# A change to a kernel

A Trainium2 kernel in Tile. Each change is traced through the code before it is run; then its result is given, and at the end why.

## The inputs

From the reference program:

~~~python
D_MODEL = 1024
BATCH = 1
SEQ = 1024
DEPTH = 2
N_MIXERS = 2
HEAD_DIM = 64
N_Q_HEADS = D_MODEL // HEAD_DIM
N_KV_HEADS = N_Q_HEADS // 4
GROUP = N_Q_HEADS // N_KV_HEADS
Q_DIM = N_Q_HEADS * HEAD_DIM
KV_DIM = N_KV_HEADS * HEAD_DIM
QKV_DIM = Q_DIM + 2 * KV_DIM
WINDOW = 128
BLOCK = 128
ROT_DIM = HEAD_DIM // 4
ROPE_THETA = 500000.0
NEG_INF = -1e30
HGRN_DK = 128
HGRN_HEADS = D_MODEL // HGRN_DK
HGRN_DV = D_MODEL // HGRN_HEADS
CHUNK = 64
D_FF = 4 * D_MODEL
NORM_EPS = 1e-5
N_ATTN_LAYERS = (DEPTH + N_MIXERS - 1) // N_MIXERS
N_HGRN_LAYERS = DEPTH // N_MIXERS
kernel_name = "hybrid_swa_sink_hgrn2_sqrelu"
_drawn_inputs = setup_inputs
def setup_inputs(seed: int = 0) -> dict:
    key = jax.random.key(seed)
    ks = jax.random.split(key, 16)
    f32 = jnp.float32
    def nrm(k, shape, scale):
        return jax.random.normal(k, shape, f32) * scale
    x = jax.random.normal(ks[0], (BATCH, SEQ, D_MODEL), f32)
    positions = jnp.broadcast_to(jnp.arange(SEQ, dtype=jnp.int32)[None, :], (BATCH, SEQ))
    return {
        "x": x,
        "positions": positions,
        "mix_norm": 1.0 + nrm(ks[1], (DEPTH, D_MODEL), 0.02),
        "mlp_norm": 1.0 + nrm(ks[2], (DEPTH, D_MODEL), 0.02),
        "final_norm": 1.0 + nrm(ks[3], (D_MODEL,), 0.02),
        "attn_w_qkv": nrm(ks[4], (N_ATTN_LAYERS, D_MODEL, QKV_DIM), D_MODEL ** -0.5),
        "attn_b_qkv": nrm(ks[5], (N_ATTN_LAYERS, QKV_DIM), 0.02),
        "attn_sinks": nrm(ks[6], (N_ATTN_LAYERS, N_Q_HEADS), 0.5),
        "attn_w_o": nrm(ks[7], (N_ATTN_LAYERS, Q_DIM, D_MODEL), Q_DIM ** -0.5),
        "hgrn_w_in": nrm(ks[8], (N_HGRN_LAYERS, D_MODEL, 4 * D_MODEL), D_MODEL ** -0.5),
        "hgrn_g_norm": 1.0 + nrm(ks[9], (N_HGRN_LAYERS, HGRN_HEADS * HGRN_DV), 0.02),
        "hgrn_w_o": nrm(ks[10], (N_HGRN_LAYERS, HGRN_HEADS * HGRN_DV, D_MODEL), D_MODEL ** -0.5),
        "hgrn_lower_bounds": nrm(ks[11], (DEPTH, HGRN_HEADS * HGRN_DK), 0.1),
        "mlp_w_up": nrm(ks[12], (DEPTH, D_MODEL, D_FF), D_MODEL ** -0.5),
        "mlp_w_down": nrm(ks[13], (DEPTH, D_FF, D_MODEL), D_FF ** -0.5),
    }
def setup_inputs(seed=0):
    import zlib
    import numpy as np
    out = dict(_drawn_inputs(seed))
    spreads = {}
    factors = {'mix_norm': 4.24,
     'final_norm': 8.943,
     'attn_sinks': 37.87,
     'hgrn_g_norm': 22.663,
     'hgrn_lower_bounds': 8.0,
     'mlp_norm': 5.717}
    for name, (base, spread) in spreads.items():
        noise = np.random.default_rng([zlib.crc32(name.encode()), seed]).standard_normal(out[name].shape)
        drawn = base * np.exp(spread * noise) if base else spread * noise
        out[name] = __import__('jax').numpy.asarray(drawn.astype(out[name].dtype))
    for name, factor in factors.items():
        out[name] = (out[name] * factor).astype(out[name].dtype)
    return out
~~~

## The kernel

This version passes the check below. Parts that the changes do not touch are left out, as marked.

~~~python
import heapq
from contextlib import ExitStack
import numpy as np
import concourse.bass as bass
import concourse.tile as tile
from concourse import mybir
from concourse.masks import make_identity
F32 = mybir.dt.float32
F32R = mybir.dt.float32r
I32 = mybir.dt.int32
AF = mybir.ActivationFunctionType
ALU = mybir.AluOpType
AX = mybir.AxisListType
P = 128
T = 1024
D = 1024
KT = D // P
NH = 2
TH = T // NH
# ... lines 20 to 22 left out
N_PAR = 6 * KT
NHQ = 16
NG = 4
HD = 64
# ... lines 27 to 34 left out
BUFS = {"a": 60, "t": 18, "m": 6, "sm": 8, "wr": 6, "wh": 5, "wl": 5, "p": 4, "q": 4}
# ... lines 36 to 42 left out
    def __init__(self, buf, steps=(), part=None):
        self.buf, self.steps, self.part = buf, steps, part
# ... lines 45 to 50 left out
    def bitcast(self, dt):
        return self._then("bitcast", (dt,), {})
# ... lines 53 to 69 left out
        self.freed, self.previous, self.read = 0.0, None, {}
# ... lines 71 to 94 left out
class Op:
    __slots__ = ("ways", "tail", "bufs", "first", "before", "after", "banks", "table", "rank", "form", "index",
                 "wait", "ready", "engine", "begin", "end", "late", "then")
# ... lines 98 to 111 left out
TABLES = {AF.Sqrt: "sqrt", AF.Sin: "sin", AF.Exp: "exp", AF.Tanh: "exp"}
# ... lines 113 to 121 left out
HK = KT // 2
# ... lines 123 to 125 left out
class Schedule:
# ... lines 127 to 130 left out
    def add(self, ways, outs, ins, tail=0.0, form=None, table=None):
        op = Op()
        op.ways, op.tail, op.form, op.table, op.index = ways, tail, form, table, len(self.ops)
        lead = self.lead
        if any(isinstance(v, View) and v.buf.tag == "p" for v in ins):
            lead = max(lead, EVACUATE)
        op.late = None
        at = len(self.ops) if self.group is None else self.group
        op.rank, op.after, op.first = (at - lead, len(self.ops)), [], []
        before, bufs = set(), {}
        for views, writes in ((ins, False), (outs, True)):
            for v in views:
                if isinstance(v, View):
                    bufs[v.buf] = None
                    before.update(v.buf.conflicts(v.part, writes))
        for views, writes in ((ins, False), (outs, True)):
            for v in views:
                if isinstance(v, View):
                    v.buf.note(op, v.part, writes)
        before.discard(op)
        op.bufs, op.before = list(bufs), list(before)
        op.banks = [v.buf for v in ins if isinstance(v, View) and v.buf.tag in "pq"]
        for b in op.bufs:
            if b.uses == 0:
                op.first.append(b)
                self.tags.setdefault((id(b.pool), b.tag), []).append(b)
            b.uses += 1
            b.users.append(op)
        for o in before:
            o.after.append(op)
        self.ops.append(op)
# ... lines 162 to 267 left out
    def backward(self, done):
        end = max(op.end for op in done)
        place, heaps, free_at = {}, {e: [] for e in ENGINES}, dict.fromkeys(ENGINES, end)
        for k, op in enumerate(done):
            place[op], op.then, op.wait, op.late = k, [], 0, end
# ... lines 273 to 289 left out
        def push(op):
            heapq.heappush(heaps[op.engine], (-op.late, -place[op], op))
# ... lines 292 to 294 left out
        while any(heaps.values()):
            e = max((e for e in ENGINES if heaps[e]), key=lambda e: min(free_at[e], heaps[e][0][2].late - heaps[e][0][2].tail))
            _, _, op = heapq.heappop(heaps[e])
            op.late = min(free_at[e], op.late - op.tail) - op.ways[e][1]
            if e == "PE":
                op.late = min(op.late, op.begin)
            free_at[e] = op.late
            for o, gap in behind[op]:
                o.late = min(o.late, op.late - gap)
# ... lines 304 to 306 left out
        for op in done:
            if op.engine != "PE":
                op.rank = (op.late, op.index)
# ... lines 310 to 329 left out
class Net:
    def __init__(self, ctx, tc, io):
        self.nc, self.io = tc.nc, io
        self.s = Schedule()
        self.n = 0
        self.x = None
        self.pool = ctx.enter_context(tc.tile_pool(name="sb", bufs=1))
        self.pp = ctx.enter_context(tc.tile_pool(name="ps", bufs=1, space=bass.MemoryType.PSUM))
        self.dram = ctx.enter_context(tc.tile_pool(name="dr", bufs=1, space=bass.MemoryType.DRAM))
        nc = self.nc
        self.par = self.const((P, N_PAR))
        self.ones = self.const((P, P))
        self.memset(self.ones, 1.0)
        self.mean = self.const((P, 1))
        self.memset(self.mean, 1.0 / D)
        self.eps = self.const((P, 1))
        self.memset(self.eps, EPS)
        zero = self.t(F32, (P, P))
        self.memset(zero, 0.0)
        self.warm(zero)
        self.ident = self.const((P, P))
        self.square = [self.const((P, BPH)) for _ in range(NH)]
        self.op("Pool", nc.gpsimd.affine_select, [self.ident], [zero], 300,
                self.ident, zero, [[-1, P]], ALU.not_equal, 1.0, base=0, channel_multiplier=1)
    def warm(self, zero, n=WARM, tag="p", cost=430.0):
        ps = self.psum(tag)
# ... lines 356 to 360 left out
    def const(self, shape, dt=F32):
        return self.tile(f"c{self.n}", 1, shape, dt)
    def a(self, dt=F32, shape=(P, TH)):
        return self.tile("a", BUFS["a"], shape, dt)
    def t(self, dt=F32, shape=(P, TH), tag="t"):
        return self.tile(tag, BUFS[tag], shape, dt)
    def psum(self, tag="p"):
        return self.tile(tag, BUFS[tag], (P, TH), F32, self.pp)
    def op(self, engine, fn, outs, ins, cost, *args, tail=0.0, form=None, table=None, **kw):
        self.s.add({engine: self.call(fn, *args, **kw) + (cost,)}, outs, ins, tail, form, table)
# ... lines 371 to 374 left out
    def keep(self, v):
        d = self.tile(f"d{self.n}", 1, (P, TH), F32, self.dram)
        self.dma(d, v, 4 * P * TH)
        return d
    def dma(self, out, in_, nbytes, least=450.0, late=0.0):
        tail = LOAD if isinstance(out, View) and out.buf.tag[0] != "d" else STORE
        self.op("SP", self.nc.sync.dma_start, [out], [in_], max(least, nbytes / 320.0), out, in_, tail=tail + late)
    def dma_add(self, out, y):
        self.op("Pool", self.nc.gpsimd.dma_start, [out], [out, y], 900.0, out, y, accum_op=ALU.add, tail=SUM)
    def dma_sum(self, out, x, *more):
        self.dma(out, x, 4 * P * TH)
        for y in more:
            self.dma_add(out, y)
    def memset(self, out, value, e="DVE", late=()):
        self.op(e, self.engine(e).memset, [out], list(late), 300, out, value)
    def engine(self, e):
        return self.nc.gpsimd if e == "Pool" else self.nc.vector
    def act(self, out, in_, func, n=TH, bias=None, scale=1.0, accum=None, more=0.0):
        kw, cost = {}, (52 if in_.buf.tag in "pq" else 94) + n * 0.834 + more
        if bias is not None:
            kw["bias"] = bias
            cost += 95
        if not isinstance(scale, float):
            cost += 95
        if accum is not None:
            kw["accum_out"] = accum
            cost += 95
        self.op("ACT", self.nc.scalar.activation, [out] + [accum] * (accum is not None), [in_, bias, scale], cost,
                out, in_, func, scale=scale, table=TABLES.get(func), **kw)
    def copy(self, out, in_, n=TH, engines=("ACT",), psum=True, more=0.0):
        ways = {"ACT": self.call(self.nc.scalar.copy, out, in_) + ((52 if psum else 94) + n * 0.834 + more,)}
        ways["DVE"] = self.call(self.nc.vector.tensor_copy, out, in_) + (70 + n * (1.04 if psum else 0.52),)
        self.s.add({e: ways[e] for e in engines}, [out], [in_])
    def tt(self, e, out, x, y, alu, n=TH, more=0.0):
        cost = {"DVE": 70 + n * 1.04 + more, "Pool": 147 + n * 2.105}
        engines = ("DVE",) if e == "any" else (e,)
        ways = {e: self.call(self.engine(e).tensor_tensor, out, x, y, alu) + (cost[e],) for e in engines}
        self.s.add(ways, [out], [x, y])
    def stt(self, out, x, scalar, y, op0, op1, n=TH, more=0.0):
        self.op("DVE", self.nc.vector.scalar_tensor_tensor, [out], [x, scalar, y], 70 + n * 1.04 + more + 60 * isinstance(scalar, View),
                out, x, scalar, y, op0, op1)
    def ts(self, e, out, x, s1, s2, op0, op1=None, n=TH, psum=False):
        cost = 68 + n * (1.04 if psum else 0.52) if e == "DVE" else 176 + n * 3.33
        cost += 60 * (isinstance(s1, View) and e == "DVE")
        rest = () if op1 is None else (op1,)
        self.op(e, self.engine(e).tensor_scalar, [out], [x, s1, s2], cost, out, x, s1, s2, op0, *rest)
    def mm(self, out, lhsT, rhs, start, stop, n=TH, rate=1.0, form="whole", late=(), **kw):
        cost = FULL.get(n, n / 2.25 + 4) if rate == 1.0 else n * rate / 2.4 + 4
        self.op("PE", self.nc.tensor.matmul, [out], [lhsT, rhs, *late], cost, out, lhsT, rhs, start=start, stop=stop, form=form, **kw)
# ... lines 424 to 428 left out
    def transpose(self, out, in_):
        self.op("PE", self.nc.tensor.transpose, [out], [in_, self.ident], 109, out, in_, self.ident, form="whole")
    def gain(self, which, kt):
        return self.par[:, which * KT + kt : which * KT + kt + 1]
    def raw(self, src):
        r = self.tile("wr", BUFS["wr"], (P, TH), F32)
        self.dma(r, src, 4 * P * TH)
        return r
    def weight_split(self, z, first=0, engines=("ACT",), parts=False):
        hi, lo = (self.tile(tag, BUFS[tag], (P, TH), F32R) for tag in ("wh", "wl"))
        c, n = slice(first, TH), TH - first
        if parts:
            for i, part in enumerate(PAIR):
                self.copy(hi[:, part].only(i), z[:, part], TH // 2, engines[i : i + 1], False)
        else:
            self.copy(hi[:, c], z[:, c], n, engines, False)
        self.tt("any", lo[:, c], z[:, c], hi[:, c].bitcast(F32), ALU.subtract, n)
        return hi, lo
# ... lines 447 to 451 left out
    def blocks(self, w):
        return [(hi[:, c : c + P], lo[:, c : c + P]) for hi, lo in w for c in range(0, TH, P)]
    def split(self, src, new=None, sign=1.0):
        hi, lo = ((new or self.a)(F32R) for _ in range(2))
        if sign > 0:
            self.copy(hi, src, TH, psum=False)
            self.tt("any", lo, src, hi.bitcast(F32), ALU.subtract)
        else:
            self.act(hi, src, AF.Copy, scale=sign)
            self.stt(lo, src, sign, hi.bitcast(F32), ALU.mult, ALU.subtract)
        return hi, lo
    def load_x(self, halves=range(NH)):
        self.x = self.x or [[None] * NH for _ in range(KT)]
        for hf in halves:
            for kt in range(KT):
                self.x[kt][hf] = self.a()
                self.dma(self.x[kt][hf], self.io["x"][hf, kt], 4 * P * TH)
# ... lines 469 to 477 left out
    def token_rstd(self, acc, inner=1.0, outer=1.0, n=TH, keep=False, more=(), busy=(0, 0)):
        ps = self.psum("q")
        nb = n // P
        parts = [acc, *more]
        for i, z in enumerate(parts):
            self.s.group = len(self.s.ops)
            for j in range(nb):
                first, last = (j == 0, j == nb - 1) if more else (True, True)
                for b in range(0, P, QB):
                    self.mm(ps[b : b + QB, j : j + 1], z[:, j * P + b : j * P + b + QB], self.mean, i == 0 and first,
                            i == len(parts) - 1 and last, QB, 1.28, "columns", skip_group_check=bool(more))
            self.s.group = None
            if busy[i > 0]:
                self.warm(self.ident, busy[i > 0], "q", 217.0)
        v, y, z = (self.t(F32, (P, BPH), "sm")[:, :nb] for _ in range(3))
        self.ts("DVE", v, ps[:, :nb], inner, EPS, ALU.mult, ALU.add, 4)
        self.act(y, v, AF.Sqrt, 4)
        self.op("DVE", self.nc.vector.reciprocal, [y], [y], 100, y, y)
        self.tt("DVE", z, y, y, ALU.mult, 4)
        self.stt(z, v, -0.5 * outer, z, ALU.mult, ALU.mult, 4)
        if keep:
            y, r = self.const((P, BPH)), y
        else:
            r = y
# ... lines 502 to 508 stand in the diff
                self.pool.tile([P, TH], F32, tag=f"{tag}_{k}", name=f"{tag}_first{k}", bufs=1)
    def spread(self, y, n=TH, r=None):
        r = (r or self.psum("q"))[:, :n]
        for j in range(n // P):
            self.mm(r[:, j * P : j * P + P], y[:, j : j + 1].to_broadcast([P, P]), self.ident, True, True, P, 4)
        return r
    def rstd(self, acc, inner=1.0, outer=1.0, n=TH):
        return self.spread(self.token_rstd(acc, inner, outer, n), n)
    def scaled(self, which, hf):
        h = []
        for kt in range(KT):
            x, gain = self.x[kt][hf], self.gain(which, kt)
            hi, lo = self.a(F32R), self.a(F32R)
            if which == hf == kt == 0:
                for i, c in enumerate(PAIR):
                    self.act(hi[:, c].only(i), x[:, c].only(i), AF.Copy, TH // 2, scale=gain)
            else:
                self.act(hi, x, AF.Copy, scale=gain)
            self.stt(lo, x, gain, hi.bitcast(F32), ALU.mult, ALU.subtract)
            h.append((hi, lo))
        total = self.sum_squares([self.x[kt][hf] for kt in range(KT)])
# ... lines 530 to 533 left out
    def square_relu(self, m, hf, c, psum):
        r = c
        if psum:
            r = self.t()
            self.act(r, c, AF.Relu)
            self.stt(r, c, 0.0, r, ALU.max, ALU.mult)
        else:
            on_dve = self.call(self.nc.vector.scalar_tensor_tensor, c, c, 0.0, c, ALU.max, ALU.mult)[0]
            steps = [self.call(self.nc.scalar.activation, c, c, func)[0] for func in (AF.Relu, AF.Square)]
            def on_act():
                for step in steps:
# ... lines 545 to 553 stand in the diff
        self.tt("DVE", self.square[hf], y, y, ALU.mult, 4)
        self.spill(hf)
# ... lines 556 to 601 stand in the diff
        yield from self.begin(2 + layer)
        if not layer:
            self.weigh(0)
    def mlp_second(self):
        self.first = [self.pair_first(m) for m in range(FIRSTS[self.layer])]
        x = self.finish(2 + self.layer, keep=True)
        if not self.layer:
# ... lines 609 to 615 left out
    def strassen_weights(self, first, second, done=(), inner=()):
# ... lines 617 to 620 left out
        self.tt("any", s2, s1, a[0, 0], ALU.subtract)
        self.tt("any", s3, a[0, 0], a[1, 0], ALU.subtract)
        self.tt("any", s4, a[0, 1], s2, ALU.subtract)
        order = [(1, a[0, 0]), (5, s1), (2, a[0, 1]), (6, s2), (3, s4), (7, s3), (4, a[1, 1])]
        order = [(name, z) for name, z in order if name not in done]
        own = {2: a[0, 1], 3: s4, 5: s1}
        for leaf, rows, names, places in inner:
            if rows:
                up, low = (z if isinstance(z, View) else own[z] if isinstance(z, int) else self.raw(z) for z in rows)
# ... lines 630 to 632 left out
                self.tt("any", upper[:, R], upper[:, L], up[:, L], ALU.subtract, 2 * P)
                self.tt("any", lower[:, L], up[:, L], low[:, L], ALU.subtract, 2 * P)
                self.tt("any", lower[:, R], up[:, R], upper[:, R], ALU.subtract, 2 * P)
                self.rows[leaf] = {"12": up, "56": upper, "73": lower, "4": low}
            for name, place in zip(names, places):
                order.insert(place, ((leaf, name), self.rows[leaf][name]))
        self.fourth, self.fifth = s4, s1
# ... lines 640 to 646 stand in the diff
            self.dma(z, kept[j], 4 * P * TH)
            u.append(z)
        L, R = slice(0, 2 * P), slice(2 * P, TH)
        part = lambda x, c, k: tuple(z[:, c].only(k) for z in x)
        x, t = {1: [part(own[j], L, "L") for j in range(2)]}, [self.t() for _ in range(2)]
# ... lines 652 to 658 stand in the diff
                f(z[:, c], j)
        each(t[0], lambda z, j: self.tt("any", z, u[j][:, R], u[j][:, L], ALU.subtract, 2 * P))
        if not homes:
            for name, parts in list(x.items()):
                x[name] = [self.tile(f"d{self.n}", 1, (P, TH), F32, self.dram) for _ in range(2)]
                for d, halves in zip(x[name], zip(*parts)):
                    for c, z in zip((L, R), halves):
                        self.dma(d[:, c].only(c.start), z.bitcast(F32), 4 * P * 2 * P)
            split(5, t[0])
        else:
# ... lines 669 to 676 stand in the diff
        each(t[0], lambda z, j: self.tt("any", z, u[j + 2][:, L], z, ALU.subtract, 2 * P))
        split(4, t[0])
        each(t[1], lambda z, j: self.tt("any", z, u[j + 2][:, R], u[j][:, R], ALU.subtract, 2 * P))
        split(7, t[1])
        return x
    def inner_products(self, leaf, w, x, sums, steps, fresh=()):
        main, side = (self.psum()[:, : 2 * P] for _ in range(2))
# ... lines 684 to 687 left out
        for step in steps:
            for name in step:
                ps, tile, first, start, (i, c) = of[name]
                y = x[name]
                if len(y) == 2 and isinstance(y[0], View):
                    got = [self.t(F32R) for _ in y]
                    for z, k in zip(got, y):
                        self.dma(z.bitcast(F32), k, 4 * P * TH)
# ... lines 696 to 708 left out
    def pair_first(self, m):
# ... lines 710 to 713 left out
        main, own, u1 = self.psum("q"), self.psum(), self.t()
        self.product(main, w[0], self.b[1], True)
        self.copy(u1, main)
        self.product(own, w[1], self.b[2], True)
        self.tt("DVE", u1, own, u1, ALU.add)
        self.square_relu(m, 0, u1, False)
        return main
    def pair(self, m, x, leaves):
# ... lines 722 to 748 left out
        main = self.first[m] if begun else self.psum("q")
        side = self.psum() if m < FIRSTS[self.layer] - 2 else self.psum("q")
# ... lines 751 to 763 left out
        elif not begun:
            own = self.psum()
            self.product(main, w[1], x[1], True)
            u1 = read(main)
            self.product(own, w[2], x[2], True)
            self.tt("DVE", u1, own, u1, ALU.add)
# ... lines 770 to 794 left out
        if leaves and last:
            u3 = self.t()
            z4 = self.inner_products(4, w, self.quarters[4], [self.sums[4][-1][1], u3], ((1, 2), (6,), (5, 7), (3, 4)))
            next(z4)
        self.product(main, w[7], x[7], False)
        if leaves and last:
            next(z4)
            self.copy(u3, main)
        else:
            u3 = read(main)
# ... lines 805 to 807 left out
        if odd or not leaves:
            upper_right(p5, m + half, u3)
        else:
            self.sums[5].append((m + half, u3))
# ... lines 812 to 823 left out
        self.sums[4].append((m + half, u3))
# ... lines 825 to 829 left out
            for n, u in self.sums[3][-2:]:
                self.square_relu(n, 1, u, False)
            for n, u in self.sums[4][-2:]:
                self.square_relu(n, 0, u, False)
    def mlp(self, cut):
        x = self.mlp_second()
        for m in range(MT // 2):
# ... lines 837 to 843 stand in the diff
            self.pair(m, x, m >= INNER[self.layer])
            if self.layer and m == 1:
                self.weigh(0)
                self.weigh(1)
        yield from self.down(cut)
    def hidden(self, i, hf, p):
        z = self.t()
        self.dma(z, self.hid[p + i * MT // 2, hf], 4 * P * TH)
        return z
    def operands(self, name, p, T, S, held=False):
        a = lambda i, k: self.raw(self.io["down"][self.layer, k, p, :, i])
        h = lambda i, hf: self.hidden(i, hf, p)
        def sum_of(tile, x, y, alu=ALU.subtract):
            self.tt("any", tile, x, y, alu)
# ... lines 858 to 880 left out
        got = self.split(w) if held else self.weight_split(w), self.split(x)
# ... lines 882 to 884 left out
    def down(self, cut):
        n, ahead = MT // 2, 2
        T, S, y = {}, {}, {}
        main = [self.psum("q") for _ in range(HK)]
        side = [self.psum() for m in range(HK)]
# ... lines 890 to 900 left out
        def run_pass(names, held=0, kept=()):
            ws, todo = {}, list(range(n))
            for p in range(n):
                while todo and todo[0] <= p + ahead or (todo and todo[0] >= n - held and p >= n - held - 1):
                    q = todo.pop(0)
                    for name in names:
                        ws[name, q] = self.operands(name, q, T, S, q >= n - held or (name, q) in kept)
                if p < n - held:
                    products([name for name in names if (name, p) not in kept], [p], ws, True, n - held - 1)
            return ws
        def scaled_sum(hf, out, z, tokens=slice(0, TH)):
# ... lines 912 to 916 left out
        def residual(m, hf):
            z = self.a()
            self.dma(z, self.x[m][hf], 4 * P * TH)
            return z
        ws = run_pass((1, 5), kept=[(5, n - 1)])
# ... lines 922 to 933 left out
        for hf in range(NH):
            self.copy(self.r[hf], self.spread(self.square[hf], r=side[hf]))
# ... lines 936 to 974 left out
        for tokens in PAIR:
            for m in range(HK):
                products((3,), range(n - held, n), ws, False, n - 1, tokens, [m])
                scaled_sum(1, self.x[m][1], side[m][:, tokens], tokens)
            yield 1, tokens
    def rope_tables(self):
        n = T // NCH
# ... lines 982 to 987 stand in the diff
        for i, f in enumerate(INV_FREQ):
            k = i // 2 * QB
            self.memset(freq[k : k + QB, i % 2 : i % 2 + 1].only(i), f, "Pool", [late])
        self.ts("DVE", row, row, NCH.bit_length() - 1, 1, ALU.logical_shift_right, ALU.bitwise_and, 1)
        self.op("DVE", self.nc.vector.tensor_copy, [pair[:, 1:]], [row], 100, pair[:, 1:], row)
        self.ts("DVE", pair[:, :1], pair[:, 1:], -1.0, 1.0, ALU.mult, ALU.add, 1)
        self.tt("DVE", freq, freq, pair, ALU.mult, 2)
        self.tt("DVE", freq[:, :1], freq[:, :1], freq[:, 1:], ALU.add, 1)
        freq = freq[:, :1]
        self.op("DVE", self.nc.vector.tensor_copy, [posf], [pos], 100, posf, pos)
        self.ts("DVE", ang, posf, freq, None, ALU.mult, None, n)
        self.trig = []
        for shift in (0.25, 0.0):
            turns, r = self.const((P, n)), self.const((P, n))
            self.ts("DVE", turns, ang, float(0.5 / np.pi), shift, ALU.mult, ALU.add, n)
            self.ts("DVE", turns, turns, MAGIC, MAGIC, ALU.add, ALU.subtract, n)
            self.stt(r, turns, -TWO_PI[0], ang, ALU.mult, ALU.add, n)
            self.stt(r, turns, -TWO_PI[1], r, ALU.mult, ALU.add, n)
            self.stt(r, turns, -TWO_PI[2], r, ALU.mult, ALU.add, n)
            if shift:
                self.ts("DVE", r, r, float(np.pi / 2), None, ALU.add, None, n)
            self.ts("DVE", r, r, PI_DOWN, -PI_DOWN, ALU.min, ALU.max, n)
            self.act(r, r, AF.Sin, n)
            self.trig.append(r)
        minus = self.const((P, n))
        self.ts("DVE", minus, self.trig[1], -1.0, None, ALU.mult, None, n)
        kept = []
        for z in (self.trig[0], self.trig[1], minus):
            d = self.tile(f"d{self.n}", 1, (P, n), F32, self.dram)
            self.dma(d, z, 4 * P * n)
            kept.append(d)
        self.trig = kept
    def table(self, hf, keys):
# ... lines 1021 to 1027 left out
        for z, k, d in ((cos, 0, 0), (cos, half, 0), (sin, 0, 2), (sin, half, 1)):
            src = self.trig[d].rearrange("(i c) t -> i (c t)", i=h)[:, hf * TH : hf * TH + TH]
            self.dma(z[k : k + n].only(k), src.unsqueeze(1).to_broadcast([h, n // h, TH]), 4 * n * TH, 600.0, 5300.0)
        return cos, sin
    def attention_constants(self):
        self.sink = self.const((P, NHQ))
        self.dma(self.sink, self.io["sinks"].partition_broadcast(P), 4 * P * NHQ)
        W = NG * HD
        self.bias_v, self.bias = self.const((P, W)), self.const((P, 10))
        self.dma(self.bias_v, self.io["bv"].partition_broadcast(P), 4 * P * W)
        self.dma(self.bias, self.io["bqk"], 4 * P * 10)
        self.ts("DVE", self.bias[:, 2:], self.bias[:, 2:], HD**-0.5, None, ALU.mult, None, 8)
        diff = self.t(I32, (P, P))
        self.op("Pool", self.nc.gpsimd.iota, [diff], [], 300, diff, pattern=[[1, P]], base=0, channel_multiplier=-1)
        self.prev_mask = self.const((P, P), I32)
        self.ts("DVE", self.prev_mask, diff, 0, None, ALU.is_gt, None, P)
        self.own_t = self.const((P, P))
        self.ts("DVE", self.own_t, diff, 0, None, ALU.is_ge, None, P)
        self.neg = self.const((P, 1))
        self.memset(self.neg, NEG)
# ... lines 1048 to 1050 left out
    def channels(self, ps, r, bias, tables=None):
        z, hi, lo = self.t(), self.t(F32R), self.t(F32R)
        self.tt("DVE", z, ps, r, ALU.mult)
        if tables is None:
            self.act(hi, z, AF.Identity, bias=bias)
            self.stt(lo, z, bias, hi.bitcast(F32), ALU.add, ALU.subtract)
            return hi, lo
# ... lines 1058 to 1066 left out
        self.copy(hi, y, TH, psum=False)
        self.tt("DVE", lo, y, hi.bitcast(F32), ALU.subtract)
        return hi, lo
    def keys(self, hf, ps, r, tables):
# ... lines 1071 to 1075 left out
        read = lambda s: [f"{hf}{s}{d}" for d in (0, ROT, ROT // 2, 3 * ROT // 2, 2 * ROT)]
        rows = self.dk.rearrange("(g s d) t -> g s d t", g=NG, s=2)
        for i, (first, end) in enumerate(K_SPANS):
# ... lines 1079 to 1083 left out
            for g in range(NG):
                src = [rows[g, s][:, a * P : b * P].only(*read(s)) for s in range(2)]
                for k in range(0, P, HD):
                    self.dma(ks[g][k : k + HD, c].bitcast(F32).only(*((m, k) for m in range(a, b))), src[0], 4 * HD * n, 600.0, 800.0)
                self.dma(kl[g][:HD, c].bitcast(F32).only(*range(a, b)), src[1], 4 * HD * n, 600.0, 800.0)
    def rows_out(self, d, heads, parts, pieces, hf=None):
        for s, z in enumerate(parts):
            for rows, first in pieces:
# ... lines 1092 to 1096 left out
                self.dma(to, z[rows].bitcast(F32), 4 * n * TH, 600.0, 1600.0 if len(pieces) == 1 else 4800.0)
# ... lines 1098 to 1103 left out
    def k_tiles(self, i):
        if self.ks[i] is None:
            late = [] if i else [self.x[KT - 1][0]]
            self.ks[i] = [self.a(F32R) for _ in range(NG)]
            self.kl[i] = [self.a(F32R) for _ in range(NG)]
            for z in self.kl[i]:
                self.memset(z[HD:].bitcast(F32).only("o"), 0.0, "Pool", late)
            if K_SPANS[i][0] < 0:
                for z in self.ks[i]:
                    self.memset(z[:, :P].bitcast(F32).only((-1, 0), (-1, HD)), 0.0, "Pool", late)
                for z in self.kl[i]:
                    self.memset(z[:HD, :P].bitcast(F32).only(-1), 0.0, "Pool", late)
        return self.ks[i], self.kl[i]
    def first_loads(self):
        ahead = []
# ... lines 1119 to 1124 stand in the diff
                ahead.append(self.raw(self.io["wqkv"][0, kt // 2][:, c : c + TH]))
            x = self.x[kt][0] = self.a()
            if kt:
                self.dma(x, self.io["x"][0, kt], 4 * P * TH)
            else:
                for i, c in enumerate(PAIR):
                    self.dma(x[:, c].only(i), self.io["x"][0, kt][:, c], 4 * P * TH // 2)
        self.s.lead = 0
        return ahead
    def qkv(self, hf, h, r, ahead=()):
        W = NG * HD
        shares, tables = [self.a() for _ in range(2)], None
        for cg in range(3):
            if cg == 0:
                kp, vp = ([self.psum() for _ in range(2)] for _ in range(2))
            else:
                qp = [self.psum() for _ in range(4)]
            for kt in range(KT):
                self.s.lead = LEAD
                c = kt % 2 * TH
                known = cg == 0 and kt < len(ahead)
                raw = ahead[kt] if known else self.raw(self.io["wqkv"][cg, kt // 2][:, c : c + TH])
                start = kt == cg == hf == 0
                w = self.weight_split(raw, engines=("DVE", "ACT") if start else ("ACT",), parts=start)
                self.s.lead = 0
                hh, hl = h[kt]
                first, last = kt == 0, kt == KT - 1
                for b in range(BPH if cg == 0 else 0):
                    tok = slice(b * P, b * P + P)
                    hi = hh[:, tok].only(b // 2) if start else hh[:, tok]
                    self.mm3(vp[b // 2][:, b % 2 * W : b % 2 * W + W], (hi, hl[:, tok]), tuple(z[:, :W].only(0) if start else z[:, :W] for z in w), first and b % 2 == 0,
# ... lines 1156 to 1160 left out
            if cg == 0:
                total = self.spread(r)
                for z, scale in zip(shares, (1.0, HD**-0.5)):
                    self.act(z, total, AF.Copy, scale=scale)
# ... lines 1165 to 1171 left out
    def value(self, n, ps, r):
# ... lines 1173 to 1176 left out
        self.stt(v, ps, r, self.bias_v, ALU.mult, ALU.add, W)
        if n % 2 == 0:
            self.dv.append(self.a(F32, (P, 2, W)))
        if n:
            before = self.v[(n - 1) // 2][:, (n - 1) % 2].only(n - 1)
            self.tt("any", self.dv[n // 2][:, n % 2].only(n), v, before, ALU.subtract, W)
    def attend(self, hf, out):
        blocks = range(hf * BPH, hf * BPH + BPH)
        for gp in range(NG // 2):
            stacks = [[self.a(F32R) for _ in range(4)] for _ in range(2)]
            for k, z in enumerate(sum(stacks, [])):
                self.dma(z.bitcast(F32), self.dq[hf, gp][k * P : k * P + P], 4 * P * TH, late=1000.0)
            for e in range(2):
# ... lines 1190 to 1192 left out
                sign = 1.0 if hf == gp else -1.0
                for n in blocks[::4]:
# ... lines 1195 to 1198 left out
                    self.values(g, n, parts, out, sign)
    def values(self, g, n, parts, out, sign):
        both = [y for block in parts for y, v in block]
        po = [self.psum("q").rearrange("p (h s) -> p h s", h=2) for _ in range(2)]
# ... lines 1203 to 1207 left out
        for b in range(2):
            for j in range(2):
                self.act(out[g, j][:, b * 2 * P : b * 2 * P + 2 * P].only(n + 2 * b), po[b][:, j], AF.Copy, 2 * P, scale=sign)
    def attend_block(self, g, n, stacks):
# ... lines 1212 to 1216 left out
        self.ts("Pool", m[:, :, P : P + 1], self.sink[:, 4 * g : 4 * g + 4].unsqueeze(2), 1.0, None, ALU.mult, None, 4)
        scores = [self.psum("q").rearrange("p (h s) -> p h s", h=2) for _ in range(2)]
# ... lines 1219 to 1222 left out
        for jj, ps in enumerate(scores):
            mj = m[:, 2 * jj : 2 * jj + 2, :P].only(jj)
            self.copy(mj, ps[:, :, P:], 2 * P)
            prev = ps[:, :, :P] if n else self.neg.unsqueeze(2).to_broadcast([P, 2, P])
            mask = self.prev_mask.unsqueeze(1).to_broadcast([P, 2, P])
            self.op("DVE", self.nc.vector.copy_predicated, [mj], [mask, prev], 70 + 2 * P * 1.04, mj, mask, prev)
        mx, den = self.t(F32, (P, 4), "sm"), self.t(F32, (P, 4), "sm")
        self.op("DVE", self.nc.vector.tensor_reduce, [mx], [m], 610, mx, m[:, :, : P + 1], AX.X, ALU.max, negate=True)
# ... lines 1231 to 1235 left out
        pt = self.psum("q").rearrange("p (h s) -> p h s", h=4)
        for j in range(4):
            self.transpose(pt[:, j], m[:, j, :P])
        own, v = self.t(F32, (P, 4, P)), self.v[n // 2].only(n)[:, n % 2, g * HD : g * HD + HD]
        mask = self.own_t.unsqueeze(1).to_broadcast([P, 4, P])
        if n:
            y = self.t(F32, (P, 4, P))
            self.copy(y, pt)
            self.tt("any", own, y, mask, ALU.mult)
            parts = [(y, self.v[(n - 1) // 2].only(n - 1)[:, (n - 1) % 2, g * HD : g * HD + HD]),
                     (own, self.dv[n // 2].only(n)[:, n % 2, g * HD : g * HD + HD])]
        else:
            self.tt("DVE", own, pt, mask, ALU.mult)
            parts = [(own, v)]
        return parts
    def proj_weight(self, name, p, kept):
        a = lambda i, k: self.io["wo"][k, p, :, i]
        self.s.lead = LEAD
        if name in (1, 2, 4):
            z = self.raw(a(*{1: (0, 0), 2: (0, 1), 4: (1, 1)}[name]))
        elif name == 5:
            z = kept[p] = self.a()
            self.dma_sum(z, a(1, 0), a(1, 1))
        elif name == 6:
# ... lines 1260 to 1266 stand in the diff
        return w
    def o_proj(self, out, b):
        kept, ready, p1, p5, later, x = {}, {}, [], [], [], {k: [] for k in range(1, 8)}
        order = [(name, p) for name in (1, 2, 5, 3, 6, 7, 4) for p in range(HK)]
        main = [self.psum() for _ in range(HK)]
        b00, n10 = b
        for p in range(HK):
            x[1].append(self.split(b00[p]))
        for p in range(HK):
            x[2].append(self.split(n10[p], sign=-1.0))
        def product(name, bank, start, stop=True):
            more = {} if start else {"skip_group_check": True}
            todo = order.index((name, 0))
            for p in range(HK):
                for q in order[: todo + p + 1 + 1]:
                    if q not in ready:
                        ready[q] = self.proj_weight(*q, kept)
# ... lines 1284 to 1288 left out
        def residual(m, hf):
            z = self.a()
            self.dma(z, self.io["x"][hf, m], 4 * P * TH)
# ... lines 1292 to 1298 left out
        for m in range(HK):
            z = self.x[m][0] = residual(m, 0)
            self.tt("DVE", z, main[m], z, ALU.add)
            self.copy(main[m], p1[m], psum=False)
        n01 = [out[1][p // 2, p % 2] for p in range(HK)]
        t = b00
        for p in range(HK):
            self.dma_add(t[p], n01[p])
            x[5].append(self.split(t[p]))
        yield from product(5, main, False)
        for m in range(HK):
            z = p1[m]
            self.tt("DVE", z, main[m], z, ALU.subtract)
            p5.append(z)
# ... lines 1313 to 1319 stand in the diff
            self.dma_add(t[p], n10[p])
            x[4].append(self.split(t[p]))
            self.dma_add(b11[p], n01[p])
            x[7].append(self.split(b11[p]))
        side = [self.psum("q") for _ in range(HK)]
        yield from product(3, side, True)
        yield from product(6, main, False)
# ... lines 1327 to 1336 left out
        for m in range(HK):
            z = self.a()
            self.tt("DVE", z, p5[m], main[m], ALU.subtract)
            self.dma_add(z, self.io["x"][0, m + HK])
            later.append(z)
        for m in range(HK):
            z = self.x[m + HK][1] = residual(m + HK, 1)
            self.tt("DVE", z, z, main[m], ALU.subtract)
        yield from product(4, side, True)
        for m in range(HK):
            z = self.x[m + HK][0] = later[m]
            self.tt("DVE", z, z, side[m], ALU.subtract)
# ... lines 1349 to 1370 left out
    def hgrn_constants(self):
        bounds = self.const((P, 2 * KT))
        self.dma(bounds, self.io["lb"], 4 * P * 2 * KT)
        l0, l1 = (bounds[:, i * KT : i * KT + KT] for i in range(2))
        top, e0, e1, lb = (self.const((P, KT)) for _ in range(4))
        self.tt("DVE", top, l0, l1, ALU.max, KT)
        for e, l in ((e0, l0), (e1, l1)):
            self.tt("DVE", e, l, top, ALU.subtract, KT)
# ... lines 1379 to 1384 left out
        self.tt("DVE", lb, lb, e0, ALU.subtract, KT)
        self.f_mul, self.f_add = self.const((P, KT)), self.const((P, KT))
        self.ts("DVE", self.f_mul, lb, -0.5, 0.5, ALU.mult, ALU.add, KT)
# ... lines 1388 to 1392 left out
        self.ts("DVE", si, si, QB - 1, None, ALU.bitwise_and, None, QB)
        self.tt("DVE", bits, si, ti, ALU.bitwise_xor, QB)
        self.diag = self.const((P, QB))
        self.ts("DVE", self.diag, bits, 0, None, ALU.is_equal, None, QB)
        self.level_mask = []
        for lg in range(LEVELS):
            mask, later = self.const((P, QB), I32), self.t(I32, (P, QB))
            self.ts("DVE", mask, bits, lg, None, ALU.logical_shift_right, None, QB)
            self.ts("DVE", mask, mask, 1, None, ALU.is_equal, None, QB)
            self.ts("DVE", later, ti, 1 << lg, None, ALU.bitwise_and, None, QB)
            self.ts("DVE", later, later, 0, None, ALU.is_gt, None, QB)
            self.tt("DVE", mask, mask, later, ALU.mult, QB)
            self.level_mask.append(mask)
    def put_by(self, views):
        return [self.keep(v.bitcast(F32)) for v in views]
    def take_back(self, kept):
        views = [self.a(F32R) for _ in kept]
        for v, k in zip(views, kept):
            self.dma(v.bitcast(F32), k, 4 * P * TH)
        return views
    def fetched(self, operands):
        return [self.take_back(z) if isinstance(z, list) else z for z in operands]
    def two_first(self, which, e, x):
        self.s.lead = LEAD
        w = [self.weight_split(self.raw(self.io["win"][which[0], e][:, c : c + TH])) for c in (0, TH)]
        self.s.lead = 0
        main, own, y0 = self.psum(), self.psum(), self.t()
# ... lines 1420 to 1424 left out
    def two(self, which, e, x, out, begun=None):
        w = self.strassen_weights(*(self.io["win"][i, e] for i in which), (1, 2) if begun else ())
        main, y0 = begun or (self.psum(), self.t())
        side, own = self.psum(), begun or self.psum()
# ... lines 1429 to 1461 left out
        for hf in range(NH):
# ... lines 1463 to 1477 left out
        for hf in range(NH):
# ... lines 1479 to 1490 left out
    def recurrence(self, e, gates, totals, out):
        nc = self.nc
        NC = NH * BPH
# ... lines 1494 to 1507 left out
        def merge(lg, part):
            H = 1 << lg
# ... lines 1510 to 1521 left out
        late, bank = visit([(sum(qs, []), ks)])
        own = bank[:, : NC * 48].rearrange("p (c n s) -> p c n s", c=NC, s=3)
        for hf, (q, k) in enumerate(zip(qs, ks)):
# ... lines 1525 to 1529 left out
        self.op("DVE", nc.vector.tensor_tensor, [scores], [own, self.diag], 70 + NC * QB * 1.04, pairs(scores), own[:, :, :, :2],
                pairs(self.diag.unsqueeze(1).to_broadcast([P, NC, QB])), ALU.mult)
# ... lines 1532 to 1537 left out
        late, bank = visit([(sum(q1, []), k1), (q2, k2)])
        part = bank[:, : NC * QB // 2].rearrange("p (c t) -> p c t", c=NC)
        for hf, (q, k) in enumerate(zip(q1, k1)):
# ... lines 1541 to 1553 left out
        late, bank = visit([(qs, ks), (q4, k4)])
# ... lines 1555 to 1562 left out
        late, bank = visit([(q5, k5), (q6, k6)])
        top = bank[:, : NC * QB // 2].rearrange("p (c t) -> p c t", t=QB)
        cross = bank[:, TH // 2 :].rearrange("p (c t) -> p c t", t=CH)
        for hf, (q, k) in enumerate(zip(q5, k5)):
# ... lines 1567 to 1569 left out
        for hf, (q, k) in enumerate(zip(q6, k6)):
# ... lines 1571 to 1577 left out
        for hf in range(NH):
# ... lines 1579 to 1593 left out
        for hf, (q, k) in enumerate(zip(qs, ks)):
# ... lines 1595 to 1635 left out
    def first_double(self, qs, ks, tot, tots):
        n, new = TH // 2, []
        for hf in range(NH):
# ... lines 1639 to 1647 left out
    def second_double(self, qs, ks, tot, tots, at):
        n, new, out = TH // 4, [], ([], [])
        for hf in range(NH):
# ... lines 1651 to 1665 left out
    def double(self, H, qs, ks, tot, tots, at, apart=None):
        n, new, out = TH // (2 * H), [], ([], [])
        for hf in range(NH):
# ... lines 1669 to 1727 left out
    def hgrn_out(self, x, totals):
        kept, y, r = {}, {}, [self.a() for _ in range(NH)]
# ... lines 1730 to 1753 left out
        for hf in range(NH):
# ... lines 1755 to 1785 left out
        for kt in range(KT):
# ... lines 1787 to 1795 left out
        self.rs.append(self.token_rstd(self.sum_squares([self.x[kt][1] for kt in range(KT)]), keep=True))
# ... lines 1797 to 1801 left out
        before = iter(())
# ... lines 1803 to 1812 left out
    def final(self, hf, tokens=slice(0, TH)):
# ... lines 1814 to 1846 left out
    before = iter(())
# ... lines 1848 to 1852 left out
        before = unit
    run(before)
def layout(i):
    f = np.ascontiguousarray
    col = lambda v: v.reshape(-1, P).T
    par = np.concatenate(
# ... lines 1859 to 1903 left out
    for hf, _ in net.mlp(False):
# ... lines 1905 to 1907 left out
    for hf, tokens in net.mlp(True):
# ... lines 1909 to 1916 left out
~~~

## The check

Each version is built for the chip and then run in the instruction-level simulator with its race detector on. The run must end, and the outputs must be finite and agree with the reference within bounds. A version can fail by a data race, a semaphore race, a deadlock, NaN or inf, wrong values, a read of memory that it has not written, or a refusal by the build. The simulator fills memory that was never written with NaN and refuses most reads of bytes that still belong to an earlier tile. Tile gives a tile its slot at its first write; tiles of one tag take their slots in the order in which the code first writes them, while other ready work may be reordered; a deadlock over slots is found when the kernel is built. The race detector takes semaphore waits and drains, with what follows from them, as order. Queue order serves between TensorE's matmuls and transposes, except in the row-tile case below; on another engine it does not order a compute instruction's write after an earlier compute instruction's read, whatever the distance. It also counts as data races, when nothing orders them, two engines on one PSUM bank and 32-partition quadrant, reads included; two matmuls from different row tiles of one tiling mode into one bank and quadrant; and two Pool instructions in which different Q7 cores both read or both write the same 16 partitions, the cores being counted from each operand's start partition. A wait on an engine's compute instruction covers its earlier compute instructions. Most reads of SBUF or PSUM bytes last written under another tensor's name are refused, padding included.

## Change 1, to the kernel above

~~~diff
--- before.py
+++ after.py
@@ -502,7 +502,7 @@
         self.stt(y, z, 1.5 * outer, r, ALU.add, ALU.mult, 4)
         return y
     def lay_out(self):
-        for v in (self.par, self.ones, self.ident, self.prev_mask, self.mean, self.eps, self.neg, *self.square[:1]):
+        for v in (self.par, self.minus, self.ones, self.ident, self.prev_mask, self.mean, self.eps, self.neg, *self.square[:1]):
             v.buf.handle()
         for tag in ("a", "t", "wr", "wh", "wl"):
             for k in range(BUFS[tag]):
@@ -545,9 +545,9 @@
                     step()
             self.s.add({"ACT": (on_act, 2 * (94 + TH * 0.834) + 150)}, [c], [c])
         self.hid[m, hf] = self.keep(r)
-    def gained(self, which, kt, hf):
-        u = self.t()
-        self.act(u, self.x[kt][hf], AF.Copy, scale=self.gain(which, kt))
+    def gained(self, which, kt, hf, sign=1.0):
+        u, k = self.t(), which * KT + kt
+        self.act(u, self.x[kt][hf], AF.Copy, scale=self.gain(which, kt) if sign > 0 else self.minus[:, k : k + 1])
         return u
     def weigh(self, hf):
         y = self.token_rstd(self.sum_squares([self.x[kt][hf] for kt in range(KT)]))
@@ -556,46 +556,52 @@
     def begin(self, which):
         self.b, self.u = {k: [] for k in range(1, 8)}, []
         for kt in range(KT):
-            u = self.gained(which, kt, 0)
-            self.b[1 + kt // HK].append(self.split(u))
+            sign = 1.0 if kt < HK else -1.0
+            u = self.gained(which, kt, 0, sign)
+            self.b[1 + kt // HK].append(self.split(u, sign=sign))
             self.u.append(self.keep(u))
             yield
     def finish(self, which, upper_first=False, keep=False):
-        x, t, q01, q11 = self.b, [], [], []
+        x, t, n01, q11 = self.b, [], [], []
         self.u3, self.u5 = [], []
-        def stored(j):
-            z = self.t()
-            self.dma(z, self.u[j], 4 * P * TH)
-            return z
         def lower():
             for j in range(HK):
-                q01.append(self.gained(which, j, 1))
-                t.append(stored(j))
-                self.tt("any", t[j], q01[j], t[j], ALU.subtract)
-                x[5].append(self.split(t[j]))
+                n01.append(self.gained(which, j, 1, -1.0))
+                z = self.t()
+                self.dma(z, self.u[j], 4 * P * TH)
+                t.append(z)
+                self.tt("any", z, z, n01[j], ALU.add)
+                x[5].append(self.split(z, sign=-1.0))
                 if keep:
-                    self.u5.append(self.keep(t[j]))
+                    self.u5.append(self.keep(z))
         def upper():
             for j in range(HK):
                 q11.append(self.gained(which, j + HK, 1))
                 x[3].append(self.split(q11[j]))
                 if keep:
                     self.u3.append(self.keep(q11[j]))
+        def add(z, y):
+            if keep:
+                self.dma_add(z, y)
+            else:
+                if not isinstance(y, View) or y.buf.tag[0] == "d":
+                    d, y = y, self.t()
+                    self.dma(y, d, 4 * P * TH)
+                self.tt("any", z, z, y, ALU.add)
         for part in (upper, lower) if upper_first else (lower, upper):
             part()
         for j in range(HK):
-            self.tt("any", t[j], q11[j], t[j], ALU.subtract)
+            self.tt("any", t[j], q11[j], t[j], ALU.add)
             x[6].append(self.split(t[j]))
         for j in range(HK):
-            self.tt("any", q01[j], q11[j], q01[j], ALU.subtract)
-            x[7].append(self.split(q01[j]))
+            add(n01[j], q11[j])
+            x[7].append(self.split(n01[j]))
         self.u4 = []
         for j in range(HK):
-            z = stored(j + HK)
-            self.tt("any", z, z, t[j], ALU.subtract)
-            x[4].append(self.split(z))
+            add(t[j], self.u[j + HK])
+            x[4].append(self.split(t[j], sign=-1.0))
             if keep:
-                self.u4.append(self.keep(z))
+                self.u4.append(self.keep(t[j]))
         return x
     def mlp_first(self, layer):
         self.layer, self.hid, self.y = layer, {}, {}
@@ -640,7 +646,7 @@
         w = {name: self.weight_split(z, 2 * P * (isinstance(name, tuple) and name[1] == "4")) for name, z in order}
         self.s.lead = 0
         return w
-    def inner_operands(self, own, kept, homes, stream=False):
+    def inner_operands(self, own, kept, homes, stream=False, sign=-1.0):
         u = []
         for j in range(HK):
             z = self.t()
@@ -652,7 +658,7 @@
         x[2], x[3] = ([tuple(z[:, c] for z in own[j]) for j in range(2, HK)] for c in (L, R))
         new = self.t if stream else lambda dt: self.t(dt, tag=next(homes))
         def split(name, z):
-            y = self.split(z, new if homes else self.t)
+            y = self.split(z, new if homes else self.t, sign)
             x[name] = [tuple(v[:, c] for v in y) for c in (L, R)] if homes and not stream else self.put_by(y)
         def each(z, f):
             for j, c in enumerate((L, R)):
@@ -669,8 +675,12 @@
             x[5] = []
         for j, c in enumerate((L, R) if homes else ()):
             hi, lo = part(own[j], R, "R")
-            self.copy(hi, t[0][:, c], 2 * P, psum=False)
-            self.tt("any", lo, t[0][:, c], hi.bitcast(F32), ALU.subtract, 2 * P)
+            if sign > 0:
+                self.copy(hi, t[0][:, c], 2 * P, psum=False)
+                self.tt("any", lo, t[0][:, c], hi.bitcast(F32), ALU.subtract, 2 * P)
+            else:
+                self.act(hi, t[0][:, c], AF.Copy, 2 * P, scale=sign)
+                self.stt(lo, t[0][:, c], sign, hi.bitcast(F32), ALU.mult, ALU.subtract, 2 * P)
             x[5].append((hi, lo))
         each(t[0], lambda z, j: self.tt("any", z, u[j + 2][:, R], z, ALU.subtract, 2 * P))
         split(6, t[0])
@@ -837,7 +847,7 @@
             if m == INNER[self.layer]:
                 homes = iter(HOMES)
                 self.quarters = {2: self.inner_operands(self.b[2], self.u[HK:], homes),
-                                 3: self.inner_operands(self.b[3], self.u3, None),
+                                 3: self.inner_operands(self.b[3], self.u3, None, sign=1.0),
                                  4: self.inner_operands(self.b[4], self.u4, homes),
                                  5: self.inner_operands(self.b[5], self.u5, homes, True)}
                 self.sums, self.rows = {2: [], 3: [], 4: [], 5: []}, {}
@@ -982,6 +992,7 @@
         pos = self.const((P, n), I32)
         self.dma(pos, self.io["pos"], 4 * P * n)
         late = self.x[KT // 2][0]
+        self.op("DVE", self.nc.vector.tensor_scalar, [self.minus], [self.par, late], 100, self.minus, self.par, -1.0, None, ALU.mult)
         posf, ang = self.const((P, n)), self.const((P, n))
         row, pair, freq = self.const((P, 1), I32), self.const((P, 2)), self.const((P, 2))
         self.op("Pool", self.nc.gpsimd.iota, [row], [late], 300, row, pattern=[[0, 1]], base=0, channel_multiplier=1)
@@ -1119,6 +1130,7 @@
         self.s.lead = LEAD
         self.x = [[None] * NH for _ in range(KT)]
         self.op("ACT", self.nc.scalar.dma_start, [self.par], [self.io["par"]], 100, self.par, self.io["par"], tail=3000.0)
+        self.minus = self.const((P, N_PAR))
         for kt in range(KT):
             if kt < BUFS["wr"]:
                 c = kt % 2 * TH
@@ -1260,7 +1272,7 @@
             z = kept[p]
             self.dma_add(z, a(0, 0))
         else:
-            z = self.t(tag="m")
+            z = self.a()
             self.dma_sum(z, a(0, 0), a(1, 0), *((a(1, 1), a(0, 1)) if name == 3 else ()))
         w = self.weight_split(z)
         self.s.lead = 0
@@ -1313,7 +1325,10 @@
         yield
         b11 = [out[1][2 + p // 2, p % 2] for p in range(HK)]
         for p in range(HK):
-            self.dma_add(t[p], b11[p])
+            if p < HK // 2:
+                self.dma_add(t[p], b11[p])
+            else:
+                self.tt("DVE", t[p], t[p], b11[p], ALU.add)
             x[6].append(self.split(t[p], sign=-1.0))
             x[3].append(self.split(b11[p]))
         for p in range(HK):
~~~

### Trace

1. The diff, hunk by hunk.
   - `lay_out`: adds `self.minus` to the buffers given handles early.
   - `gained`: gains `sign`; a negative one reads its scale from `self.minus[:, k : k + 1]`.
   - `begin`: for kt = 4..7, u is negated and split with sign -1.
   - `finish`: signs are turned, `stored` is dropped, and a local `add` uses either `dma_add` or a DVE add; tag "t" and the DRAM tiles `self.u`.
   - `inner_operands`: takes `sign=-1.0` by default; the call for leaf 3 passes 1.0.
   - `rope_tables`: one DVE `tensor_scalar` writes `self.minus`.
   - `first_loads`: `self.minus` is a const of shape (P, N_PAR), 48 columns.
   - `proj_weight`: a temporary moves from tag "m" to tag "a".
   - `o_proj`: the p = 2, 3 sums `t[p] += b11[p]` move from an accumulating DMA to DVE.

2. Is `self.minus` written, under its own name, before its first read? The writer is `self.op("DVE", ... tensor_scalar, [self.minus], [self.par, late], 100, self.minus, self.par, -1.0, None, ALU.mult)`, whose argument order is the one `ts` uses. All 48 columns are written. Its input `par` is filled by the ACT-queue DMA in `first_loads`, and the dependence is carried by the listed input. `late = self.x[KT // 2][0]` also exists from `first_loads`, which creates `self.minus` before it. The first reader is `gained` with sign -1, in `begin` at kt = 4. Layer 0 attention prepares its input with `scaled`, so `begin` belongs to later parts. `act` lists `scale` among its inputs, so the edge exists. The highest index read is which*8+7, at most 47. Closed.

3. Is the scale operand legal? A [128,1] fp32 pointer scale in SBUF is an operand ACTIVATE takes. In the negative `split`, `scale=-1.0` is a float immediate. Both are legal.

4. The algebra of `begin`. For kt = 0..3, u = q00 and `b[1]` = q00, unchanged. For kt = 4..7, u = -q10; `split(u, sign=-1.0)` gives hi = round(q10) and lo = (-1·u) - hi = q10 - hi. So `b[2]` = q10 as before, and the stored `self.u[4:]` = -q10.

5. The algebra of `finish`, j = 0; j = 1..3 are alike.
   - n01 = -q01. z loads u[0] = q00 and becomes q00 - q01. `x[5]` is split with -1, giving q01 - q00, as before; `u5` holds the negative.
   - `x[3]` = q11 and `u3` = q11, unchanged in sign.
   - t = q11 + (q00 - q01), which equals the old q11 - (q01 - q00); `x[6]` is split with +1, so it agrees.
   - n01 + q11 = q11 - q01 = the old `x[7]`.
   - t + u[4] = t - q10; the old `x[4]` was q10 - t, and the split with -1 restores it. `u4` holds the negative.

   At j = 3 the index is `self.u[7]`, present. Closed.

6. Do the readers of the stored values follow? `inner_operands` gets `self.u[HK:]` (negative), `u3` (positive, with `sign=1.0`), `u4` and `u5` (negative, default -1). Every printed derived sum uses entries of one `kept` list, so each is linear and simply negated; `split(name, z)` passes `sign` on. Views `x[1]`, `x[2]`, `x[3]` come from `own`, already positive. Only leaf 3 has `homes` None, and `if homes` skips the hand-written block there. For the others, that block does `act(hi, ..., AF.Copy, 2 * P, scale=sign)` then `stt(lo, ..., sign, hi..., mult, subtract)`, which is the negative split at width 256. `n` lands in its fourth and seventh positional places. Closed.

7. Does `add` race with reads of the same bytes? With `keep`, `dma_add(n01[j], q11[j])` follows the DVE add that read n01. `dma_add(t[j], self.u[j + HK])` follows the split for `x[6]` that read t. The Trainium skill warns that an accumulating DMA reads its destination and writes later, so another access must wait on its semaphore. `dma_add` names `out` as both output and input, so earlier readers and writers and the following split are all dependences, which Tile turns into waits. The destination is fp32 SBUF, the sources fp32 SBUF or DRAM, and the queue is Pool, where accumulation belongs. The `u5` store reads t earlier; the later DVE write waits for it. `keep(t[j])` for `u4` comes after the add. Closed.

8. The path without `keep`: `self.u[j + HK]` is a tile with a tag beginning with "d", so it is loaded into a new t tile and added on DVE. `q11[j]` has tag "t", so it is added directly. Both are plain fp32 SBUF operands. Closed.

9. Could tag "t" (18 slots) deadlock? Before: q01, t, q11, four each, plus one loaded z: 13. After: n01, t, q11 are 12, plus one y only without `keep`. Order of first writes in `lower` remains n01 then z. No growth. Closed.

10. Does moving names 3 and 7 to tag "a" exhaust 60 slots? The temporary is written, split at once by `weight_split(z)`, and dead after that, so it adds one live tile at a point of program order. When `product(3, ...)` starts, live tiles of the tag include the splits of 3, 4, 6, 7 (32), about 4 residuals, about 4 in `p5` and 4 in `kept`: about 44. During `product(5, ...)`, where (3, 0) is prepared, they include about 8 splits, 16 attention tiles and 12 others: at least 36. Some lifetimes lie in lines left out, but the printed ones leave room. By program order the earliest pending operation then always finds a slot. The remaining doubt is small.

11. The DVE sum for p = 2, 3: `t[p]` and `b11[p]` are fp32 [128, 512] SBUF tiles, both inputs starting at partition 0, so the quadrant rule holds. The writers are ACT copies in `values` and, for t, an earlier `dma_add` of n01; both are tracked. The following `dma_add(t[p], n10[p])` waits on this add and on the split. Closed.

12. Space: tags a, t, wr, wh, wl hold 94 tiles of 2 KiB, and "m" six more of about that size, some 200 KiB of about 208. Printed constants come to roughly 7 KiB, and `self.minus` adds 192 bytes. Constants in left-out lines keep the total from being formed, so a refusal for space cannot be excluded. `lay_out` itself needs `self.minus` to exist, which `first_loads` provides alongside the load of `par`.

13. Weighing: every sign closes, no new name is read before it is written, and slot demand grows by one in a tag with room. The riskiest new access is the accumulating DMA into `t[j]` from DRAM; it closes with `[out], [out, y]` in `dma_add`. What remains open is the tight SBUF total and unseen lifetimes of tag "a". The forecast is a pass.

Verdict before the run: it passes the check (chance of passing: 83 in 100).

### Result

The version passed the check.

## Why change 1 passed

A near version read memory that it had not written, or went out of bounds:

~~~text
RuntimeError: Attempt to read data for sbuf tensor c01_65 (id: 6) accessed memory that's uninitialized
~~~

From that version to this one:

~~~diff
--- before.py
+++ after.py
@@ -339,6 +339,4 @@
         nc = self.nc
         self.par = self.const((P, N_PAR))
-        self.minus = self.const((P, N_PAR))
-        self.ts("DVE", self.minus, self.par, -1.0, None, ALU.mult, None, N_PAR)
         self.ones = self.const((P, P))
         self.memset(self.ones, 1.0)
@@ -995,4 +993,5 @@
         self.dma(pos, self.io["pos"], 4 * P * n)
         late = self.x[KT // 2][0]
+        self.op("DVE", self.nc.vector.tensor_scalar, [self.minus], [self.par, late], 100, self.minus, self.par, -1.0, None, ALU.mult)
         posf, ang = self.const((P, n)), self.const((P, n))
         row, pair, freq = self.const((P, 1), I32), self.const((P, 2)), self.const((P, 2))
@@ -1132,4 +1131,5 @@
         self.x = [[None] * NH for _ in range(KT)]
         self.op("ACT", self.nc.scalar.dma_start, [self.par], [self.io["par"]], 100, self.par, self.io["par"], tail=3000.0)
+        self.minus = self.const((P, N_PAR))
         for kt in range(KT):
             if kt < BUFS["wr"]:
@@ -1326,5 +1326,8 @@
         b11 = [out[1][2 + p // 2, p % 2] for p in range(HK)]
         for p in range(HK):
-            self.dma_add(t[p], b11[p])
+            if p < HK // 2:
+                self.dma_add(t[p], b11[p])
+            else:
+                self.tt("DVE", t[p], t[p], b11[p], ALU.add)
             x[6].append(self.split(t[p], sign=-1.0))
             x[3].append(self.split(b11[p]))
~~~

The easiest place to break was the new table of negated gains. `self.minus` is computed from `self.par`, and `self.par` has no contents until the `dma_start` in `first_loads`.

The near version made the table in the constructor, right after `self.par = self.const((P, N_PAR))`, with `self.ts("DVE", self.minus, self.par, -1.0, ...)`. By the code of `Schedule.add`, an operation gets its dependences from accesses already noted. That read was therefore added before the load, and nothing could make it wait for the load. Its run stopped on uninitialized data in `c01_65`. The tensor is likely `self.par`, the first constant, since constants are tagged `f"c{self.n}"`; the message does not name the reading instruction.

In the passing version the load is added in `first_loads`. The multiply stands in `rope_tables` with inputs `[self.par, late]`. Its `late = self.x[KT // 2][0]` needs a tile that `first_loads` creates, so the read comes after the load in code order and is ordered behind it. The `scale` in `act`'s input list then orders the use in `gained` behind the multiply.

The sign changes also hold. Each negated sum is split with `sign=-1.0`, while leaf 3, whose stored `q11` stays positive, is passed `sign=1.0`.

On a chip. No chip run of this version is shown, and a pass in the simulator leaves that open.

The trace in hindsight. The forecast was right. Step 2 decided it: it found the writer of `self.minus`, the load of `self.par` before it, and the reader after it. Steps 4 to 6 recount correctly: the operands in `x[4]` to `x[7]` equal the old ones. Step 12's "roughly 7 KiB" of constants rested on left-out sizes such as `NCH`, and step 10's slot counts partly on unseen lifetimes. Step 2's place for `begin` also rested partly on left-out call sites. The pass settles, for the build and simulator, the two doubts left open: SBUF space, and slots of tag "a" after `z = self.a()` replaced the "m" tile.

To carry over. When a change adds a table derived from a loaded parameter, check that the operation computing it is added after the operation that loads the parameter, because this scheduler orders a read only behind writes already recorded.
